# A change to a kernel

A Trainium2 kernel in raw Bass. Each change is traced through the code before it is run; then its result is given, and at the end why.

## The inputs

From the reference program:

~~~python
D_MODEL = 1024
BATCH = 1
SEQ = 1024
DEPTH = 1
ATTN_HEADS = 4
ATTN_QK_DIM = 64
ATTN_V_DIM = 2 * ATTN_QK_DIM
ATTN_WIDTH = ATTN_HEADS * ATTN_V_DIM
QK_COLS = ATTN_HEADS * ATTN_QK_DIM
Q_BLOCK = 128
CONV_WIDTH = D_MODEL // 4
CONV_KERNEL = 31
SSM_WIDTH = D_MODEL // 4
SSM_GROUP = 16
SSM_GROUPS = SSM_WIDTH // SSM_GROUP
SSM_STATE = 64
MIX_WIDTH = ATTN_WIDTH + CONV_WIDTH + SSM_WIDTH
IN_COLS = 4 * QK_COLS + ATTN_WIDTH + 2 * CONV_WIDTH + SSM_WIDTH
REL_BUCKETS = 32
REL_MAX_EXACT = REL_BUCKETS // 2
REL_MAX_DIST = 128
N_EXPERT_GROUPS = 4
EXPERTS_PER_GROUP = 8
N_EXPERTS = N_EXPERT_GROUPS * EXPERTS_PER_GROUP
TOP_K_IN_GROUP = 2
EXPERT_FF = D_MODEL // 2
MOE_BLOCK = 256
RMS_EPS = 1e-6
LN_EPS = 1e-5
kernel_name = "hymba_diffattn_conformer_s5_hmoe"
~~~

The reference program's inputs, by name, type and shape:

~~~text
x: float32 [1, 1024, 1024]
rel_bias: float32 [32, 4]
ln1_g: float32 [1, 1024]
w_in: float32 [1, 1024, 2304]
lam_q1: float32 [1, 64]
lam_k1: float32 [1, 64]
lam_q2: float32 [1, 64]
lam_k2: float32 [1, 64]
subln_g: float32 [1, 128]
conv_w: float32 [1, 31, 256]
conv_b: float32 [1, 256]
conv_ln_g: float32 [1, 256]
conv_ln_b: float32 [1, 256]
ssm_lam_re: float32 [1, 16, 64]
ssm_lam_im: float32 [1, 16, 64]
ssm_log_dt: float32 [1, 16]
ssm_b_re: float32 [1, 16, 64, 16]
ssm_b_im: float32 [1, 16, 64, 16]
ssm_c_re: float32 [1, 16, 16, 64]
ssm_c_im: float32 [1, 16, 16, 64]
ssm_d: float32 [1, 256]
ssm_glu_w: float32 [1, 256, 256]
ssm_glu_b: float32 [1, 256]
w_out: float32 [1, 1024, 1024]
ln2_g: float32 [1, 1024]
group_router_w: float32 [1, 1024, 4]
group_router_b: float32 [1, 4]
expert_router_w: float32 [1, 1024, 32]
expert_router_b: float32 [1, 32]
w_gate: float32 [1, 32, 1024, 512]
w_up: float32 [1, 32, 1024, 512]
w_down: float32 [1, 32, 512, 1024]
final_g: float32 [1024]
~~~

## The kernel

This version passes the check below. Parts that the changes do not touch are left out, as marked.

~~~python
import math
from contextlib import ExitStack
import numpy as np
import concourse.bass as bass
import concourse.mybir as mybir
from concourse.mybir import ActivationFunctionType as ACT
from concourse.mybir import AluOpType as ALU
from concourse.mybir import AxisListType as AX
F32 = mybir.dt.float32
BF16 = mybir.dt.bfloat16
I32 = mybir.dt.int32
U32 = mybir.dt.uint32
P = 128
D = 1024
L = 1024
KD = D // P
NT = L // P
PROWS = 25 + 62
HEADS, DK, DV = 4, 64, 128
CH = 256
# ... lines 21 to 24 left out
NC = L // CHUNK
# ... lines 26 to 28 left out
EXPERTS, EGROUPS, EPG, FF = 32, 4, 8, 512
FK = FF // P
HALF = P // 2
MAXBLK = EXPERTS + 2 * L // HALF
EXTRA = MAXBLK - EXPERTS
AHEAD = 4
NBLK = MAXBLK + AHEAD
SLOTS = 3
SLOT = 3 * KD * FF
# ... lines 38 to 42 left out
ROUND = 12582912.0
PI = 3.1415925
CHUNKS = [(1024, "v"), (2048, "ssm"), (1280, "v"), (1792, "gate"), (1536, "a"),
# ... lines 46 to 53 left out
    return out
UNITS = units()
LAST_UNIT = {c: max(n for n, u in enumerate(UNITS) if u[0] == c) for c in range(len(CHUNKS))}
EARLY_UNITS = len(UNITS) - 2
MISC = ([("conv_to_tok", i) for i in range(4)] + [("ssm_to_ch", i) for i in range(4)]
# ... lines 59 to 65 stand in the diff
    return sum(parts(j) for j in range(k))
def tile_at(k, off):
    t, r = divmod(k - off, HEADS)
    return t if r == 0 and 0 <= t < NT else None
def unit_bank(u):
# ... lines 71 to 73 left out
def build(nc, t):
    with ExitStack() as ctx:
        def sb(name, shape, dt=F32):
            return ctx.enter_context(nc.sbuf_tensor(name, shape, dt))
        def sem(name):
            return ctx.enter_context(nc.semaphore(name))
        x2_dram = nc.dram_tensor("x2_rows", [L, D], F32, kind="Internal").ap()
        band_rows = nc.dram_tensor("band_rows", [HEADS, P, 384], F32, kind="Internal").ap()
        toep_rows = nc.dram_tensor("toep_rows", [GROUPS, GCH, 2 * P], F32, kind="Internal").ap()
        h2_dram = nc.dram_tensor("h2_rows", [L, D], F32, kind="Internal").ap()
        h2_half = h2_dram.rearrange("n (h d) -> (n h) d", h=2)
        x2_half = x2_dram.rearrange("n (h d) -> (n h) d", h=2)
        RD = sb("RD", [P, 8192])
        band = sb("band", [P, HEADS, 256])
        xr = sb("xr", [P, 1024])
        W = sb("W", [P, 40960])
# ... lines 90 to 94 left out
        RG = W[:, 32768:40960]
# ... lines 96 to 99 left out
        mixT = RD[:, :].rearrange("p (k n) -> p k n", k=KD)
# ... lines 101 to 103 left out
        x2 = RG[:, 2048:5120].rearrange("p (t n) -> p t n", t=3)
# ... lines 105 to 108 left out
        convo = RD[:, 4096:6144].rearrange("p (c n) -> p c n", c=2)
# ... lines 110 to 116 left out
        st = [RG[:, 6144:7168], RG[:, 7168:8192], RD[:, 6144:7168], RD[:, 7168:8192]]
# ... lines 118 to 121 left out
        CAR = RD[:, 0:1152].rearrange("p (a t h) -> p a t h", a=PAIRS, t=9)
        CAI = RD[:, 1152:2304].rearrange("p (a t h) -> p a t h", a=PAIRS, t=9)
        VBR = RD[:, 6144:7168].rearrange("p (a i h) -> p a i h", a=PAIRS, i=CHUNK)
        VBI = RD[:, 7168:8192].rearrange("p (a i h) -> p a i h", a=PAIRS, i=CHUNK)
        s0 = 2304
        def scratch(n):
# ... lines 128 to 130 left out
            return RD[:, s0 - n:s0]
# ... lines 132 to 152 left out
        xg = [RD[:, 512 * q:512 * q + 512] for q in range(AHEAD)]
        xgT = RD[:, 2048:2560]
        actT = RD[:, 2560:2816]
        actb = RD[:, 2816:3072]
        yb = [RD[:, 3072:3584], RD[:, 3584:4096]]
        ylast = RD[:, 4096:4608]
        ends = RD[:, 5376:5376 + EXPERTS].bitcast(I32)
        counts_i = RD[:, 5664:5671].bitcast(I32)
        cur = RD[:, 5680:5681].bitcast(U32)
        pdump = RD[:, 5690:5690 + 3 + AHEAD]
        stab = RD[:, 5408:5408 + (1 + SLOTS) * MAXBLK].bitcast(I32).rearrange("p (n b) -> p n b", n=1 + SLOTS)
        down1 = RD[:, 6144:8192].rearrange("p (k n) -> p k n", k=FK)
        upgate1 = W[:, 3 * SLOT:3 * SLOT + KD * FF].rearrange("p (k g n) -> p k g n", k=KD, g=2)
        x3 = W[:, 2 * SLOT:2 * SLOT + NT * D].rearrange("p (t n) -> p t n", t=NT)
        def slot_up(s):
            return W[:, s * SLOT:s * SLOT + KD * FF].rearrange("p (h k n) -> p h k n", h=2, k=KD // 2)
        def slot_gate(s):
            return W[:, s * SLOT + KD * FF:s * SLOT + 2 * KD * FF].rearrange("p (h k n) -> p h k n", h=2, k=KD // 2)
        def slot_down(s):
            return W[:, s * SLOT + 2 * KD * FF:(s + 1) * SLOT].rearrange("p (h k n) -> p h k n", h=2, k=FK // 2)
        r0 = 0
        def route(n):
# ... lines 175 to 177 left out
            return RD[:, r0 - n:r0]
        slot1h = route(2048).rearrange("p (r n) -> p r n", r=16)
        blk1h = route(16 * NBLK).rearrange("p (r n) -> p r n", r=16)
        bval = route(32 * NBLK).rearrange("p (r n v) -> p r n v", r=16, v=2)
        before0 = r0
# ... lines 183 to 191 left out
            RR[_name] = rr[:, _o:_o + _n]
            _o += _n
        assert _o <= 704
        def rrv(name, n=None):
# ... lines 196 to 201 stand in the diff
        pv = sb("pv", [P, PROWS])
        g1, g2k = pv[:, 0:8], pv[:, 8:16]
        g2e = sb("g2e", [P, KD])
        rw = sb("rw", [P, KD, 36])
        rbias = sb("rbias", [P, 36])
# ... lines 207 to 223 left out
        rstd2 = sb("rstd2", [P, NT])
# ... lines 225 to 235 left out
        logit = gluw[:, :, :].rearrange("p k n -> p (k n)")[:, 0:NT * 36].rearrange("p (t n) -> p t n", t=NT)
        iotai = RG[:, 0:128].bitcast(I32)
        iotaf = sb("iotaf", [P, P])
        padrow = sb("padrow", [P, 1])
        toki = RG[:, 128:136].bitcast(I32)
        tokf = sb("tokf", [P, NT])
        tabi = sb("tabi", [P, NBLK], U32)
        tabg = xr[:, 0:NBLK]
        psum = ctx.enter_context(nc.psum_tensor("psum", [P, 8, 512], F32))
        def bank(i):
            return psum[:, i, :]
# ... lines 247 to 317 left out
        misc_ev = sem("misc_ev")
# ... lines 319 to 326 left out
        x2_ok = sem("x2_ok")
# ... lines 328 to 330 left out
        h2_ok = sem("h2_ok")
        h2_out = sem("h2_out")
        h2T_ps = sem("h2T_ps")
        h2T_half = sem("h2T_half")
        h2T_ok = sem("h2T_ok")
        lg_ps = sem("lg_ps")
        lg_ok = sem("lg_ok")
        gd_ok = sem("gd_ok")
        ge_ok = sem("ge_ok")
        mm_ok = sem("mm_ok")
        rank_ps = sem("rank_ps")
# ... lines 342 to 347 stand in the diff
        cur_c = sem("cur_c")
        ex_cu = sem("ex_cu")
        ex_cd = sem("ex_cd")
        ex_xT = sem("ex_xT")
# ... lines 352 to 371 left out
        g2x = g2e[:, :].rearrange("p (h c) -> p c h", h=2).unsqueeze(3)
        fgb = band[:, :, :].rearrange("p h n -> p (h n)")
        def bc(ap, shape):
            return ap.to_broadcast(shape)
# ... lines 376 to 399 left out
        set_loads = [
# ... lines 401 to 403 left out
            (rbias[:, 0:4], t["group_router_b"].to_broadcast([P, EGROUPS])),
            (rbias[:, 4:36], t["expert_router_b"].to_broadcast([P, EXPERTS])),
# ... lines 406 to 410 left out
        def _(sp):
            def load_chunk(c):
# ... lines 413 to 419 left out
                for q in range(4):
                    col = base + CH * (q % 2) + DK * (q // 2)
                    sp.dma_start(win[:, c % 3, :, DK * q:DK * q + DK], rows[:, :, col:col + DK]).then_inc(win_in[c % 3], 16)
# ... lines 423 to 429 left out
            sp.dma_start(band_rows, bc(brow[:, :].unsqueeze(1), [HEADS, P, 384])).then_inc(band_dram, 16)
# ... lines 431 to 450 left out
            def load_up(p):
                sp.dma_start(slot_up(p % SLOTS), t["w_up"][0, expert(p)].rearrange("(h p k) n -> p h k n", h=2, p=P)).then_inc(wug_in[p % SLOTS], 16)
            def load_gate(p):
                sp.dma_start(slot_gate(p % SLOTS), t["w_gate"][0, expert(p)].rearrange("(h p k) n -> p h k n", h=2, p=P)).then_inc(wug_in[p % SLOTS], 16)
            def load_down(p):
                sp.dma_start(slot_down(p % SLOTS), t["w_down"][0, expert(p)].rearrange("(h p k) n -> p h k n", h=2, p=P)).then_inc(wd_in[p % SLOTS], 16)
# ... lines 457 to 468 left out
            for i in range(NT):
                sp.wait_ge(x2_ok, 2 * i + 2)
                sp.dma_start(x2_dram[i * P:(i + 1) * P, :], x2[:, i % 3, :]).then_inc(x2_out[i % 3], 16)
                if i + 2 < NT:
                    load_x(i + 2)
                sp.wait_ge(h2_ok, i + 1)
                sp.dma_start(h2_dram[i * P:(i + 1) * P, :].rearrange("p (k n) -> p k n", k=KD),
                             mixT[:, :, i * P:(i + 1) * P]).then_inc(h2_out, 16)
# ... lines 477 to 480 left out
                    load_gate(1)
                    load_down(1)
                    sp.dma_start(fgb, t["final_g"].rearrange("(o d) -> o d", o=1).to_broadcast([P, D])).then_inc(fg_in, 16)
            load_up(2)
            load_gate(2)
            for s in range(3):
                sp.wait_ge(x2_out[s], 16 * ((NT - 1 - s) // 3 + 1))
            load_down(2)
            sp.wait_ge(idx_ok, 1)
            def last_of(p):
                return sp.value_load(ends[0:1, p:p + 1], min_val=1, max_val=MAXBLK)
            gone = {}
            for p in range(SLOTS, EXPERTS + 1):
                if p < EXPERTS:
                    gone[p] = last_of(p - SLOTS)
# ... lines 496 to 498 left out
                if p > SLOTS:
# ... lines 500 to 509 left out
        def _(pool):
            n = [0]
            def link(ins):
                n[0] += 1
                ins.then_inc(pool_c, 1)
                pool.wait_ge(pool_c, n[0])
            link(pool.memset(ident[:, :], 0.0))
            pool.affine_select(out=ident[:, :], in_=ident[:, :], compare_op=ALU.not_equal, fill=1.0, base=0,
# ... lines 518 to 532 left out
            link(pool.tensor_copy(iotaf[:, :], iotai[:, :]))
            link(pool.tensor_copy(tokf[:, :], toki[:, :]))
            link(pool.tensor_scalar(padrow[:, :], tokf[:, 0:1], float(HALF), None, ALU.is_ge))
            pool.tensor_scalar(padrow[:, :], padrow[:, :], 4.0 * L, None, ALU.add).then_inc(const_ok, 1)
            pool.wait_ge(band_in, 16)
            for h in range(HEADS):
                pool.affine_select(out=band[:, h, :], in_=band[:, h, :], compare_op=ALU.is_ge, fill=NEG / SCALE,
# ... lines 540 to 542 left out
            pool.tensor_tensor(uc, uc, bc(dbc.rearrange("p (g h) -> p g h", h=GCH).unsqueeze(2), [P, GROUPS, CHUNK, GCH]), ALU.mult).then_inc(ud_ok, 1)
# ... lines 544 to 546 left out
            for k in range(SCAN_STEPS):
                d = 1 << k
                w = [P, PAIRS, NC - d]
                pr = bc(PDR[:, k, :].unsqueeze(2), w)
                pi = bc(PDI[:, k, :].unsqueeze(2), w)
# ... lines 552 to 557 left out
                pool.tensor_tensor(a[0], a[0], a[1], ALU.subtract)
# ... lines 559 to 567 left out
            def head_scale(i):
# ... lines 569 to 571 left out
                o = mixT[:, 0:HEADS, i * P:(i + 1) * P]
                pool.tensor_tensor(o, o, bc(hrstd[:, :, i].unsqueeze(2), [P, HEADS, DV]), ALU.mult).then_inc(head_o, 1)
            for k in range(ITERS):
                i = tile_at(k, 7)
                if i is not None:
                    head_scale(i)
                i = tile_at(k, 13)
                if i is not None:
                    pool.wait_ge(ms2v_ok, i + 1)
                    pool.tensor_tensor(rstd2[:, i:i + 1], ms2v[:, i:i + 1], mhalf[:, 0:1], ALU.pow).then_inc(rstd2_ok, 1)
            pool.wait_ge(tab_ps, 1)
            pool.wait_ge(h2_out, 16 * NT)
            def gather(b):
                pool.indirect_dma_start(xg[b % AHEAD], None, h2_half,
                                        bass.IndirectOffsetOnAxis(ap=tabi[:, b:b + 1], axis=0),
                                        bounds_check=2 * L - 1, oob_is_err=False).then_inc(gather_in[b % AHEAD], 16)
            def add_rows(rows, y, done):
                pool.indirect_dma_start(x2_half, bass.IndirectOffsetOnAxis(ap=rows, axis=0), y, None,
                                        bounds_check=2 * L - 1, oob_is_err=False, compute_op=ALU.add).then_inc(done, 16)
            def block_io(b):
                pool.wait_ge(ex_xT, b + 1)
                gather(b + AHEAD)
                if b:
                    pool.wait_ge(ex_ye, b)
# ... lines 596 to 604 stand in the diff
                block_io(b)
            more = pool.value_load(counts_i[0:1, 0:1], min_val=0, max_val=EXTRA)
            def extra(k):
                if k < EXTRA:
                    with pool.If(more > k):
                        block_io(EXPERTS + k)
# ... lines 611 to 613 left out
            pool.tensor_copy(cur[:, 0:1], tabi[:, bass.ds(more + (EXPERTS - 1), 1)]).then_inc(cur_c, 1)
            got = [pool.value_load(counts_i[0:1, 1 + n:2 + n], min_val=16, max_val=16 * MAXBLK) for n in range(AHEAD + 2)]
# ... lines 616 to 629 left out
        def _(act):
            n = [0]
            def link(ins):
                n[0] += 1
                ins.then_inc(act_c, 1)
                act.wait_ge(act_c, n[0])
# ... lines 636 to 647 left out
            def evac(u):
                _, kind, i = UNITS[u]
                src = bank(unit_bank(u))
# ... lines 651 to 683 left out
            for i in range(4):
                act.wait_ge(uT_ps, i + 1)
                act.activation(UT[:, 4 * i:4 * i + 4, :].rearrange("p g c -> p (g c)"), bank(i), ACT.Copy).then_inc(uT_ev, 1)
            for i in range(4):
                act.wait_ge(wi_ps, i + 1)
                dst = (WinR, WinI)[i // 2]
                act.activation(dst[:, 4 * (i % 2):4 * (i % 2) + 4, :].rearrange("p a s -> p (a s)"), bank(i), ACT.Copy).then_inc(wi_ev, 1)
# ... lines 691 to 700 left out
            for i in range(4):
                act.wait_ge(vin_ps, i + 1)
                dst = (XR, XI)[i // 2]
                act.activation(dst[:, 4 * (i % 2):4 * (i % 2) + 4, 1:NC],
                               bank(i % 2).rearrange("p (a c) -> p a c", a=4)[:, :, 0:NC - 1], ACT.Copy).then_inc(vin_ev, 1)
# ... lines 706 to 712 left out
            def misc(n):
                kind, i = MISC[n]
                act.wait_ge(misc_ps, n + 1)
                src = bank(misc_bank(n))
                if kind == "conv_to_tok":
                    act.activation(convt[:, 2 * i:2 * i + 2, :].rearrange("p t n -> p (t n)"), src, ACT.Copy).then_inc(misc_ev, 1)
                elif kind == "ssm_to_ch":
                    c, jh = i // 2, i % 2
                    to = gT[:, c, :].rearrange("p (n j) -> p j n", j=CHUNK)[:, 4 * jh:4 * jh + 4, :]
                    act.activation(to, src.rearrange("p (j n) -> p j n", j=4), ACT.Copy).then_inc(misc_ev, 1)
                elif kind == "conv_to_ch":
                    c, half = i // 2, i % 2
                    z = convo[:, c, 512 * half:512 * half + 512]
                    act.activation(z, src, ACT.Identity, bias=lnb[:, c:c + 1], scale=lng[:, c:c + 1]).then_inc(misc_ev, 1)
                    act.wait_ge(misc_ev, n + 1)
                    act.activation(silu[:, i, :], z, ACT.Tanh, scale=0.5).then_inc(silu_t, 1)
                elif kind == "glu":
                    c, half = i // 2, i % 2
                    act.activation(glut[:, c, 512 * half:512 * half + 512], src, ACT.Tanh,
                                   bias=glub[:, c:c + 1], scale=0.5).then_inc(misc_ev, 1)
                else:
                    act.activation(mixT[:, 0:HEADS, i * P:(i + 1) * P], src.rearrange("p (h n) -> p h n", h=HEADS),
                                   ACT.Copy, scale=sg[:, 0:1]).then_inc(misc_ev, 1)
            for n_ in range(4):
                misc(n_)
# ... lines 738 to 742 left out
            for n_ in range(4, 12):
                misc(n_)
# ... lines 745 to 756 left out
            def p_evac(k, part):
# ... lines 758 to 761 left out
                act.activation(pT[k % 2][:, 4 * part:4 * part + n, :].rearrange("p k n -> p (k n)"),
                               bank(4)[:, 0:n * P], ACT.Copy).then_inc(pT_ev, 1)
            def o_evac(k):
                i, h = k // HEADS, k % HEADS
                src = bank(6)[:, 0:P]
# ... lines 767 to 770 left out
                act.activation(mixT[:, h, i * P:(i + 1) * P], src, ACT.Copy, scale=scale)
                act.activation(bank(6)[:, P:2 * P], src, ACT.Square, scale=scale, accum_out=hss[:, h, i:i + 1]).then_inc(head_ss, 1)
            act.wait_ge(conv_ok, 4)
            for k in range(ITERS):
# ... lines 775 to 789 left out
                i = tile_at(k, 8)
                if i is not None:
                    misc(FIRST_HEAD + i)
                i = tile_at(k, 12)
                if i is not None:
                    act.wait_ge(x2_ok, 2 * i + 2)
                    act.activation(mixT[:, :, i * P:(i + 1) * P], x2[:, i % 3, :].rearrange("p (c n) -> p c n", c=KD),
# ... lines 797 to 800 left out
            def tables(b):
                at = slice(b, b + 1) if isinstance(b, int) else bass.ds(b, 1)
                base = act.value_load(stab[0:1, 0, at], min_val=0, max_val=(SLOTS - 1) * SLOT)
                loads = [act.value_load(stab[0:1, 1 + n, at], min_val=1, max_val=EXPERTS) for n in range(SLOTS)]
                return base, [act.snap(v * 16) for v in loads]
            def down_copy(base, loads, used):
                for n in range(SLOTS):
# ... lines 808 to 812 left out
            def silu_gate(b):
                act.wait_ge(ex_u, b)
                act.activation(actb, bank(2)[:, 256:512], ACT.Silu).then_inc(ex_s, 1)
            def actT_evac(done):
                act.wait_ge(ex_aT, done)
                act.activation(actT, bank(1)[:, 0:256], ACT.Copy).then_inc(ex_aTe, 1)
            def y_evac(y, src, b, down, s, scat, done):
                gate = tabg[:, b:b + 1] if isinstance(b, int) else tabg[:, bass.ds(b, 1)]
# ... lines 821 to 824 left out
            def step(j, s):
# ... lines 826 to 831 left out
                if not (isinstance(b, int) and b == 0):
                    y_evac(yb[1 - s], bank(4 + (1 - s)), prev, b, 1 - s,
# ... lines 834 to 836 left out
            act.wait_ge(idx_ok, 1)
            for b in range(4):
                step(b // 2, b % 2)
            with act.Fori(2, EXPERTS // 2) as j:
# ... lines 841 to 843 left out
            def extra(k):
                if k < EXTRA:
                    with act.If(more > k):
                        step((EXPERTS + k) // 2, k % 2)
# ... lines 848 to 850 left out
            y_evac(ylast, bank(6), act.snap(more + (EXPERTS - 1)), act.snap(more + EXPERTS), 0, None, tail_y)
# ... lines 852 to 857 left out
        def _(pe):
            pe.wait_ge(const_ok, 1)
            chunk_seen = [-1]
            def unit(u, k0=0, nk=KD):
                c, kind, i = UNITS[u]
                if chunk_seen[0] != c:
                    chunk_seen[0] = c
                    before = [4 if CHUNKS[b][1] == "qk" else 1 for b in range(c % 3, c + 1, 3)]
                    pe.wait_ge(win_in[c % 3], 16 * sum(before))
# ... lines 867 to 875 left out
                out = bank(unit_bank(u))
                for k in range(k0, k0 + nk):
                    first, last = k == 0, k == KD - 1
                    if kind == "ssm":
                        ins = pe.matmul(out[:, 0:WCH], hT[:, k, i:L:CHUNK], w[:, k, :], start=first, stop=last)
# ... lines 881 to 889 left out
            pe.transpose(psum[:, 7, 0:PROWS], prow, ident[0:PROWS, 0:PROWS]).then_inc(pv_ps, 1)
            for i in range(NT):
# ... lines 892 to 894 left out
                for k in range(KD):
                    ins = pe.transpose(psum[:, 2 * (i % 2) + k // 4, P * (k % 4):P * (k % 4) + P],
                                       xt[:, i, k * P:(k + 1) * P], ident[:, :])
# ... lines 898 to 905 left out
            pe.transpose(psum[:, 1, 0:16], lrow[0:16, :], ident[0:16, 0:16])
            pe.transpose(psum[:, 1, 128:256], crow[:, 0, :], ident[:, :])
            pe.transpose(psum[:, 1, 256:384], crow[:, 1, :], ident[:, :]).then_inc(lrow_ps, 1)
# ... lines 909 to 911 left out
            for g in range(GROUPS):
                ins = pe.transpose(psum[:, g // 4, P * (g % 4):P * (g % 4) + P],
                                   uc[:, g].rearrange("p i h -> p (i h)"), ident[:, :])
# ... lines 915 to 917 left out
            for r, vb in enumerate((VBR, VBI)):
                for a in range(PAIRS):
# ... lines 920 to 922 left out
                    ins = pe.transpose(psum[:, b, P * (a % 4):P * (a % 4) + P],
                                       vb[:, a].rearrange("p i h -> p (i h)"), ident[:, :])
# ... lines 925 to 952 left out
            def misc(n):
                kind, i = MISC[n]
                if n >= 12:
                    pe.wait_ge(misc_ev, n)
                elif n >= 2:
                    pe.wait_ge(misc_ev, n - 1)
                out = bank(misc_bank(n))
                if kind == "conv_to_tok":
                    for k in range(4):
                        tt, c = 2 * i + k // 2, k % 2
                        ins = pe.transpose(out[:, P * k:P * k + P], convo[:, c, tt * P:(tt + 1) * P], ident[:, :])
                elif kind == "ssm_to_ch":
                    pe.wait_ge(gelu_ok, 1)
                    c, jh = i // 2, i % 2
                    for k in range(4):
                        ins = pe.transpose(out[:, P * k:P * k + P], yc[:, 4 * jh + k, c * P:(c + 1) * P], ident[:, :])
                elif kind == "conv_to_ch":
                    pe.wait_ge(ln_ok, 1)
                    c, half = i // 2, i % 2
                    for k in range(4):
                        ins = pe.transpose(out[:, P * k:P * k + P], convt[:, 4 * half + k, c * P:(c + 1) * P], ident[:, :])
                elif kind == "glu":
                    c, half = i // 2, i % 2
                    for k in range(2):
                        ins = pe.matmul(out, gluw[:, k, c * P:(c + 1) * P], gT[:, k, 512 * half:512 * half + 512],
                                        start=k == 0, stop=k == 1)
# ... lines 979 to 985 stand in the diff
            pe.wait_ge(conv_ev, 2)
            for n_ in range(4):
                misc(n_)
            pe.wait_ge(scan_ok, 1)
# ... lines 990 to 1003 left out
            for n_ in range(4, 12):
                misc(n_)
# ... lines 1006 to 1022 left out
            def turn(k, part):
# ... lines 1024 to 1028 left out
                for c in range(4 * part, min(4 * part + 4, i + 1)):
                    ins = pe.transpose(bank(4)[:, P * (c % 4):P * (c % 4) + P], p1[k % 3][:, c * P:(c + 1) * P], ident[:, :])
                ins.then_inc(pT_ps, 1)
            def times_v(k):
# ... lines 1033 to 1036 left out
                for c in range(i + 1):
                    ins = pe.matmul(bank(6)[:, 0:P], pT[k % 2][:, c, :], vtok[:, c, h * DV:(h + 1) * DV],
                                    start=c == 0, stop=c == i)
                ins.then_inc(o_ps, 1)
            def fill(k, part):
                if k < 4:
                    unit(EARLY_UNITS + k // 2, 4 * (k % 2) + 2 * part, 2)
                elif 8 <= k < 8 + 4 * NT:
# ... lines 1045 to 1051 left out
                    if part == 0 and own and half == 0:
                        pe.wait_ge(misc_ev, FIRST_HEAD + i + 1)
                    if part == 0 and not own and 2 * i + half:
                        pe.wait_ge(x2_ok, 2 * i + half)
                    for q in range(2):
                        c = (0 if own else 4) + 2 * part + q
                        ins = pe.matmul(bank(7), mixT[:, c, i * P:(i + 1) * P], wout[:, c, 512 * half:512 * half + 512],
# ... lines 1059 to 1078 stand in the diff
                    ins = pe.matmul(bank(5)[:, 0:36], h2T[:, c, :], rw[:, c, :], start=c == 0, stop=c == KD - 1)
                ins.then_inc(lg_ps, 1)
            for k in range(ITERS):
                if k < NI:
                    scores(k)
# ... lines 1084 to 1090 left out
                    times_v(k - 3)
                if k < 2:
                    misc(12 + 2 * k)
                    misc(13 + 2 * k)
                i = tile_at(k, 8)
# ... lines 1096 to 1105 stand in the diff
            pe.wait_ge(const_ok, 3)
            pe.matmul(bank(0)[:, 0:256], tri[:, :], mbf[:, :, :].rearrange("p t n -> p (t n)"), start=True, stop=False)
            for s in range(1, NT):
                pe.matmul(bank(0)[:, 32 * s:256], onesb[:, :], mbf[:, 0:NT - s, :].rearrange("p t n -> p (t n)"),
                          start=False, stop=s == NT - 1)
            for i in range(NT):
                ins = pe.matmul(bank(1)[:, 0:32], onesb[:, :], mbf[:, i, :], start=i == 0, stop=i == NT - 1)
            ins.then_inc(rank_ps, 1)
            for r in range(16):
                if r % 8 == 0:
                    pe.wait_ge(tab_ok, r // 8 + 1)
# ... lines 1117 to 1122 stand in the diff
                    ins = pe.transpose(bank(0)[:, P * c:P * c + P], xg[q].rearrange("p (n k) -> p k n", k=4)[:, c, :], ident[:, :])
                ins.then_inc(ex_xT, 1)
            def slot_base(b):
                at = slice(b, b + 1) if isinstance(b, int) else bass.ds(b, 1)
                return pe.value_load(stab[0:1, 0, at], min_val=0, max_val=(SLOTS - 1) * SLOT)
            def up_gate(base, part):
                for k in range(4 * part, 4 * part + 4):
                    x = xgT[:, P * (k % 4) + HALF * (k // 4):P * (k % 4) + HALF * (k // 4) + HALF]
                    near = W[:, bass.ds(base + FF * k, 2 * KD * FF)].rearrange("p (g n) -> p g n", g=2)[:, :, 0:FF // 2]
                    pe.matmul(bank(2)[0:HALF].rearrange("p (g n) -> p g n", g=2), x, near, start=k == 0, stop=k == KD - 1)
                    ins = pe.matmul(bank(2)[HALF:P], x, upgate1[:, k].rearrange("p g n -> p (g n)"), start=k == 0, stop=k == KD - 1)
                return ins
            def aT(a):
                pe.wait_ge(ex_a, a)
                for c in range(2):
                    ins = pe.transpose(bank(1)[:, P * c:P * c + P], actb.rearrange("p (n k) -> p k n", k=2)[:, c, :], ident[:, :])
# ... lines 1139 to 1150 left out
            def step(j, q):
# ... lines 1152 to 1163 left out
                if not first:
                    aT(b)
                pe.wait_ge(ex_cu, full)
                up_gate(base, 1).then_inc(ex_u, 1)
# ... lines 1168 to 1175 stand in the diff
                for q in range(4):
                    step(j, q)
            more = pe.value_load(counts_i[0:1, 0:1], min_val=0, max_val=EXTRA)
            def extra(k):
                if k < EXTRA:
                    with pe.If(more > k):
                        step((EXPERTS + k) // 4, k % 4)
# ... lines 1183 to 1185 left out
            total, last = pe.snap(more + EXPERTS), pe.snap(more + (EXPERTS - 1))
            aT(total)
            down(bank(6), last, total, None)
        @block.vector
        def _(dve):
            n = [0]
            def link(ins):
                n[0] += 1
                ins.then_inc(dve_c, 1)
                dve.wait_ge(dve_c, n[0])
# ... lines 1196 to 1202 left out
            def hT_evac(i):
                dve.wait_ge(xT_ps, i + 1)
                for b in range(2):
                    dve.tensor_tensor(hT[:, 4 * b:4 * b + 4, i * P:(i + 1) * P],
                                      bank(2 * (i % 2) + b).rearrange("p (k n) -> p k n", k=4),
                                      bc(g1[:, 4 * b:4 * b + 4].unsqueeze(2), [P, 4, P]), ALU.mult).then_inc(hT_ok, 1)
# ... lines 1209 to 1226 left out
            link(dve.tensor_tensor(lam[:, 0:1], lam[:, 3:4], lam[:, 2:3], ALU.subtract))
            dve.tensor_scalar(lam[:, 1:2], lam[:, 0:1], LAM_INIT, None, ALU.subtract).then_inc(lam_ok, 1)
# ... lines 1229 to 1231 left out
            link(dve.tensor_scalar(sv[:, 10, :], sv[:, 9, :], 1.0 / (2.0 * math.pi), ROUND, ALU.mult, ALU.add))
            link(dve.tensor_scalar(sv[:, 10, :], sv[:, 10, :], ROUND, None, ALU.subtract))
# ... lines 1234 to 1246 left out
            link(dve.tensor_scalar(sv[:, 15, :], PWR[:, 1, :], 1.0, None, ALU.subtract))
# ... lines 1248 to 1252 left out
            link(dve.tensor_tensor(sv[:, 21, :], sv[:, 18, :], sv[:, 19, :], ALU.subtract))
            dve.tensor_tensor(sv[:, 22, :], sv[:, 20, :], sv[:, 13, :], ALU.mult)
            link(dve.tensor_tensor(sv[:, 23, :], sv[:, 21, :], sv[:, 13, :], ALU.mult))
            def cmul(outr, outi, ar, ai, br, bi, t1, t2, t3, t4, neg=False):
# ... lines 1257 to 1260 left out
                dve.tensor_tensor(outr, t1, t2, ALU.add if neg else ALU.subtract)
                link(dve.tensor_tensor(outi, t3, t4, ALU.subtract if neg else ALU.add))
# ... lines 1263 to 1265 left out
            for base in (1, 2, 4):
                w = [P, base, PAIRS]
                cmul(PWR[:, base + 1:2 * base + 1, :], PWI[:, base + 1:2 * base + 1, :],
                     bc(PWR[:, base:base + 1, :], w), bc(PWI[:, base:base + 1, :], w),
# ... lines 1270 to 1277 left out
            cmul(BBR, BBI, bc(sv[:, 22, :].unsqueeze(2), w), bc(sv[:, 23, :].unsqueeze(2), w), bre, bim, *tb)
# ... lines 1279 to 1284 left out
            cmul(VBR, VBI, bc(RVR.rearrange("p t a -> p a t").unsqueeze(3), w), bc(RVI.rearrange("p t a -> p a t").unsqueeze(3), w),
                 bc(BBR.unsqueeze(2), w), bc(BBI.unsqueeze(2), w), *tv)
            dve.tensor_copy(sv[:, 20, :], sv[:, 22, :]).then_inc(vb_ok, 1)
            cmul(CAR[:, :, 1:9, :], CAI[:, :, 1:9, :],
                 bc(PWR[:, 1:9, :].rearrange("p t a -> p a t").unsqueeze(3), w),
                 bc(PWI[:, 1:9, :].rearrange("p t a -> p a t").unsqueeze(3), w),
                 bc(CAR[:, :, 0:1, :], w), bc(CAI[:, :, 0:1, :], w), *tv, neg=True)
# ... lines 1292 to 1298 left out
            for j in range(TAPS - 1, -1, -1):
                s = TAPS - 1 - j
                for c in range(2):
# ... lines 1302 to 1304 left out
                    else:
                        dve.wait_ge(tap_c, 2 * s - 1 + c)
                        ins = dve.scalar_tensor_tensor(acc[:, s:L], convh[:, c, 0:L - s], convw[:, c, j:j + 1],
                                                       acc[:, s:L], ALU.mult, ALU.add)
                    ins.then_inc(tap_c if s < TAPS - 1 else conv_ps, 1)
            dve.wait_ge(misc_ev, 4)
# ... lines 1311 to 1317 left out
            def y_add(half):
                dve.wait_ge(y_ps, half + 1)
                for r in range(2):
                    src = bank(2 * r + half).rearrange("p (g j h) -> p j g h", g=4, j=CHUNK)
# ... lines 1322 to 1327 left out
            for i in range(NT):
                ins = dve.tensor_scalar(convt[:, i, :], convt[:, i, :], lnmv[:, i, 0:1], lnr[:, i:i + 1],
                                        ALU.subtract, ALU.mult)
# ... lines 1331 to 1339 left out
            def stats(k, m):
# ... lines 1341 to 1354 left out
                if far:
                    link(dve.tensor_reduce(st_[:, 1:2], S[:, 0:far], AX.X, ALU.max))
                    ins = dve.scalar_tensor_tensor(st_[:, 2:3], st_[:, 1:2], -SCALE, st_[:, 0:1], ALU.mult, ALU.min)
                ins.then_inc(nm_ok, 1)
            def combine(k):
                nk = (k // HEADS + 1) * P
                both = smx[:, k % 2]
                dve.wait_ge(e_ok, 2 * k + 2)
                if nk > 256:
                    link(dve.tensor_tensor(both[:, :, 4:5], both[:, :, 4:5], both[:, :, 5:6], ALU.add))
                link(dve.reciprocal(rl[:, k % 8, :].unsqueeze(2), both[:, :, 4:5]))
                link(dve.scalar_tensor_tensor(both[:, 0, 6:7], rl[:, k % 8, 1:2], lam[:, 1:2], both[:, 0, 4:5], ALU.mult, ALU.mult))
                a, b = p1[k % 3][:, 0:nk], p2[k % 2][:, 0:nk]
                dve.scalar_tensor_tensor(a, b, both[:, 0, 6:7], a, ALU.mult, ALU.add).then_inc(p_ok, 1)
            def x2_half(i, half):
                cols = slice(512 * half, 512 * half + 512)
                dve.wait_ge(proj_ps, 2 * i + half + 1)
                if half == 0:
                    dve.wait_ge(xa_in[i % 2], 16 * (i // 2 + 1))
# ... lines 1374 to 1380 stand in the diff
                dve.tensor_tensor(h2T[:, 4 * b:4 * b + 4, :], bank(5).rearrange("p (k n) -> p k n", k=4),
                                  bc(g2k[:, 4 * b:4 * b + 4].unsqueeze(2), [P, 4, P]), ALU.mult).then_inc((h2T_half, h2T_ok)[b], 1)
            for k in range(ITERS):
                for half in range(2):
                    i = tile_at(k, 10 + 2 * half)
                    if i is not None:
                        x2_half(i, half)
                i = tile_at(k, 13)
# ... lines 1389 to 1394 left out
                if k == 3:
                    dve.wait_ge(misc_ev, FIRST_HEAD)
                    gl = RG[:, 2048:4096]
                    link(dve.tensor_scalar(gl, gl, 0.5, 0.5, ALU.mult, ALU.add))
                    dve.tensor_tensor(RD[:, 6144:8192], RG[:, 4096:6144], gl, ALU.mult).then_inc(ssm_ok, 1)
                    dve.wait_ge(ssm_ok, 1)
                i = tile_at(k, 7)
# ... lines 1402 to 1405 left out
                    combine(k - 1)
                i = tile_at(k, 13)
                if i is not None:
                    dve.wait_ge(rstd2_ok, i + 1)
# ... lines 1410 to 1422 stand in the diff
            dve.wait_ge(h2_out, 16 * NT)
            dve.wait_ge(const_ok, 4)
            g8, mx8, e8, me8 = (rrv(x, 64).rearrange("p (t n) -> p t n", t=NT) for x in ("g8", "mx8", "e8", "me8"))
            gi8 = rrv("gi8").bitcast(U32).rearrange("p (t n) -> p t n", t=NT)
# ... lines 1427 to 1437 left out
            link(dve.tensor_copy(g8[:, :, 0:4], logit[:, :, 0:4]))
# ... lines 1439 to 1443 left out
            dve.tensor_tensor(gdif, logit[:, :, 0:4], bc(mx8[:, :, 0:1], [P, NT, 4]), ALU.subtract)
            for r in range(2):
                ins = dve.tensor_scalar(tokv[:, 8 * r:8 * r + 8], tokf[:, :], 2.0, 2.0 * L * r - 4.0 * L, ALU.mult, ALU.add)
            link(ins)
            link(dve.tensor_copy(gix.unsqueeze(2), gi8[:, :, 0:1]))
            link(dve.tensor_tensor(goh, bc(gix.unsqueeze(2), [P, NT, 4]), bc(iotaf[:, 0:4].unsqueeze(1), [P, NT, 4]), ALU.is_equal))
            es4 = esel.rearrange("p (t g n) -> p t g n", t=NT, g=4)
            link(dve.tensor_tensor(es4, logit[:, :, 4:36].rearrange("p t (g n) -> p t g n", g=4),
                                   bc(goh.unsqueeze(3), [P, NT, 4, 8]), ALU.mult))
            link(dve.tensor_reduce(e8, es4.rearrange("p t g n -> p t n g"), AX.X, ALU.add))
# ... lines 1454 to 1456 left out
            dve.tensor_tensor(edif.unsqueeze(2), me8[:, :, 1:2], me8[:, :, 0:1], ALU.subtract).then_inc(gd_ok, 1)
# ... lines 1458 to 1460 left out
            for r in range(2):
                link(dve.tensor_copy(idx[:, r, :].unsqueeze(2), ei8[:, :, r:r + 1]))
                link(dve.scalar_tensor_tensor(idx[:, r, :], idx[:, r, :], float(EGROUPS), gix, ALU.mult, ALU.add))
            idx16 = idx.rearrange("p r t -> p (r t)")
            link(dve.tensor_tensor(MM, bc(idx16.unsqueeze(2), [P, 16, 32]), bc(iotaf[:, 0:32].unsqueeze(1), [P, 16, 32]), ALU.is_equal))
            dve.tensor_tensor(mbf, MM[:, 0:8, :], MM[:, 8:16, :], ALU.add).then_inc(mm_ok, 1)
            dve.wait_ge(ge_ok, 1)
            dve.tensor_reduce(gsum, gexp, AX.X, ALU.add)
# ... lines 1469 to 1473 left out
            dve.tensor_copy(RK[:, :, :].rearrange("p t n -> p (t n)"), bank(0)[:, 0:256])
            cnt, nb, bend, bs, ones = (ovt[:, 32 * q:32 * q + 32] for q in range(5))
            dve.memset(ones, 1.0)
            link(dve.tensor_copy(cnt, bank(1)[:, 0:32]))
            link(dve.tensor_scalar(nb, cnt, HALF / 2 - 0.5, 1.0 / HALF, ALU.add, ALU.mult))
            link(dve.tensor_scalar(nb, nb, ROUND, ROUND, ALU.add, ALU.subtract))
            link(dve.tensor_scalar(nb, nb, 1.0, None, ALU.max))
            link(dve.tensor_tensor_scan(bend, ones, nb, 0.0, ALU.mult, ALU.add))
            link(dve.tensor_tensor(bs, bend, nb, ALU.subtract))
            RK2 = RK[:, :, :]
            link(dve.scalar_tensor_tensor(RK2, bc(bs.unsqueeze(1), [P, NT, 32]), float(HALF), RK2, ALU.mult, ALU.add))
# ... lines 1485 to 1487 left out
            link(dve.tensor_reduce(row, MP, AX.X, ALU.add))
            link(dve.tensor_scalar(stp, row, HALF / 2 - 0.5, 1.0 / HALF, ALU.subtract, ALU.mult))
            link(dve.tensor_scalar(stp, stp, ROUND, ROUND, ALU.add, ALU.subtract))
            link(dve.scalar_tensor_tensor(slot, stp, -float(HALF), row, ALU.mult, ALU.add))
            gates = gate.rearrange("p r t -> p (r t)")
            for r in range(2):
                c = slice(8 * r, 8 * r + 8)
                dve.tensor_tensor(slot1h[:, c, 0:HALF], bc(slot[:, c].unsqueeze(2), [P, 8, HALF]), bc(iotaf[:, 0:HALF].unsqueeze(1), [P, 8, HALF]), ALU.is_equal)
                dve.tensor_tensor(slot1h[:, c, HALF:P], bc(slot[:, c].unsqueeze(2), [P, 8, HALF]), bc(iotaf[:, 0:HALF].unsqueeze(1), [P, 8, HALF]), ALU.is_equal)
# ... lines 1497 to 1533 stand in the diff
                loads = [dve.value_load(stab[0:1, 1 + n, at], min_val=1, max_val=EXPERTS) for n in range(SLOTS)]
                return base, [dve.snap(v * 32) for v in loads]
            def act_mul(done):
                dve.wait_ge(ex_s, done)
                dve.tensor_tensor(actb, bank(2)[:, 0:256], actb, ALU.mult).then_inc(ex_a, 1)
            def step(j, s):
# ... lines 1540 to 1546 left out
                for n in range(SLOTS):
                    dve.wait_ge(wug_in[n], loads[n])
                if not first:
                    dve.wait_ge(ex_u, b)
                src = W[:, bass.ds(base, 2 * KD * FF)].rearrange("p (g k n) -> p g k n", g=2, k=KD)[:, :, :, FF // 2:FF]
                dst = upgate1.rearrange("p k g n -> p g k n")
                dve.tensor_copy(dst[:, :, 0:4], src[:, :, 0:4]).then_inc(ex_cu, 1)
                dve.wait_ge(ex_xT, b1)
                dve.tensor_tensor(xgT.rearrange("p (c h n) -> p c h n", c=4, h=2), bank(0).rearrange("p (c h n) -> p c h n", c=4, h=2),
                                  bc(g2x, [P, 4, 2, HALF]), ALU.mult).then_inc(ex_xTe, 1)
                dve.tensor_copy(dst[:, :, 4:8], src[:, :, 4:8]).then_inc(ex_cu, 1)
            step(0, 0)
            step(0, 1)
            with dve.Fori(1, EXPERTS // 2) as j:
                for s in range(2):
                    step(j, s)
            more = dve.value_load(counts_i[0:1, 0:1], min_val=0, max_val=EXTRA)
            def extra(k):
                if k < EXTRA:
                    with dve.If(more > k):
                        step((EXPERTS + k) // 2, k % 2)
# ... lines 1568 to 1570 left out
            act_mul(dve.snap(more + EXPERTS))
# ... lines 1572 to 1592 left out
def kernel(**inputs):
# ... lines 1594 to 1602 left out
    t["out"] = nc.dram_tensor("out", (1, L, D), F32, kind="ExternalOutput").ap()
# ... lines 1604 to 1606 left out
~~~

## The check

Each version is built for the chip and then run in the instruction-level simulator with its race detector on. The run must end, and the outputs must be finite and agree with the reference within bounds. A version can fail by a data race, a semaphore race, a deadlock, NaN or inf, wrong values, a read of memory that it has not written, or a refusal by the build. The simulator fills memory that was never written with NaN and refuses most reads of bytes that still belong to an earlier tile.

## Change 1, to the kernel above

~~~diff
--- before.py
+++ after.py
@@ -59,7 +59,7 @@
         + [("conv_to_ch", i) for i in range(4)] + [("glu", i) for i in range(4)] + [("head", i) for i in range(NT)])
 FIRST_HEAD = MISC.index(("head", 0))
 NI = HEADS * NT
-ITERS = 4 * (NT - 1) + 18
+ITERS = 4 * (NT - 1) + 16
 def parts(k):
     return 1 if k // HEADS < 4 else 2
 def parts_before(k):
@@ -196,6 +196,7 @@
             return RR[name]
         mbf = route(128).bitcast(BF16).rearrange("p (t n) -> p t n", t=NT)
         ovt = route(448)
+        col = ovt[:, 204:214]
         ident = sb("ident", [P, P])
         tri = sb("tri", [P, P], BF16)
         onesb = sb("onesb", [P, P], BF16)
@@ -342,6 +343,9 @@
         tab_ok = sem("tab_ok")
         tab_ps = sem("tab_ps")
         idx_ok = sem("idx_ok")
+        ids_ok = sem("ids_ok")
+        col_ok = sem("col_ok")
+        col_ps = sem("col_ps")
         wug_in = [sem(f"wug_in{i}") for i in range(SLOTS)]
         wd_in = [sem(f"wd_in{i}") for i in range(SLOTS)]
         gather_in = [sem(f"gather_in{i}") for i in range(AHEAD)]
@@ -596,9 +600,10 @@
                     if b >= 2:
                         pool.wait_ge(scat_out[b % 2], 16 * (b // 2))
                     add_rows(tabi[:, b - 1:b], yb[(b - 1) % 2], scat_out[(b - 1) % 2])
-            pool.wait_ge(idx_ok, 1)
+            pool.wait_ge(ids_ok, 1)
             for b in range(AHEAD):
                 gather(b)
+            pool.wait_ge(idx_ok, 1)
             for s in range(3):
                 pool.wait_ge(x2_out[s], 16 * ((NT - 1 - s) // 3 + 1))
             for b in range(EXPERTS):
@@ -979,7 +984,7 @@
                 else:
                     pe.wait_ge(head_o, i + 1)
                     if i >= 2:
-                        pe.wait_ge(h2T_ok, i - 1)
+                        pe.wait_ge(lg_ok, i - 1)
                     for h in range(HEADS):
                         ins = pe.transpose(out[:, P * h:P * h + P], mixT[:, h, i * P:(i + 1) * P], ident[:, :])
                 ins.then_inc(misc_ps, 1)
@@ -1059,20 +1064,19 @@
                                         start=c == 4, stop=c == 3)
                     if own and part == 1:
                         ins.then_inc(proj_ps, 1)
-            def h2_turn(i, b):
+            def x2_turn(i, b):
                 if b == 0:
-                    pe.wait_ge(h2_ok, i + 1)
+                    pe.wait_ge(x2_ok, 2 * i + 2)
                     pe.wait_ge(misc_ev, FIRST_HEAD + min(i + 2, NT))
                 else:
                     pe.wait_ge(h2T_half, i + 1)
                 if i:
                     pe.wait_ge(lg_ok, i)
                 for c in range(4):
-                    ins = pe.transpose(bank(5)[:, P * c:P * c + P], mixT[:, 4 * b + c, i * P:(i + 1) * P], ident[:, :])
+                    ins = pe.transpose(bank(5)[:, P * c:P * c + P], x2[:, i % 3, P * (4 * b + c):P * (4 * b + c) + P], ident[:, :])
                 ins.then_inc(h2T_ps, 1)
             def logits(i):
                 pe.wait_ge(h2T_ok, i + 1)
-                pe.wait_ge(misc_ev, FIRST_HEAD + min(i + 3, NT))
                 if i == 0:
                     pe.wait_ge(rw_in, 32)
                 for c in range(KD):
@@ -1096,10 +1100,10 @@
                 if i is not None:
                     misc(FIRST_HEAD + i)
                 for b in range(2):
-                    i = tile_at(k, 14 + b)
+                    i = tile_at(k, 13 + b)
                     if i is not None:
-                        h2_turn(i, b)
-                i = tile_at(k, 17)
+                        x2_turn(i, b)
+                i = tile_at(k, 15)
                 if i is not None:
                     logits(i)
             pe.wait_ge(mm_ok, 1)
@@ -1117,6 +1121,11 @@
                 ins = pe.matmul(bank(2)[:, 0:2 * NBLK], slot1h[:, r, :], bval[:, r].rearrange("p n v -> p (n v)"),
                                 start=r == 0, stop=r == 15)
             ins.then_inc(tab_ps, 1)
+            pe.wait_ge(col_ok, 1)
+            for n_ in range(1 + SLOTS):
+                ins = pe.matmul(bank(7)[0:1, MAXBLK * n_:MAXBLK * (n_ + 1)], col[0:MAXBLK, n_:n_ + 1], ident[0:MAXBLK, 0:MAXBLK],
+                                start=True, stop=True)
+            ins.then_inc(col_ps, 1)
             def xT(q, got):
                 pe.wait_ge(gather_in[q], got)
                 for c in range(4):
@@ -1168,8 +1177,8 @@
                 xT((q + 1) % AHEAD, got)
                 if not first:
                     down(bank(4 + (1 - q % 2)), prev, b, None if isinstance(freed, int) and freed <= 0 else freed)
+            xT(0, 16)
             pe.wait_ge(idx_ok, 1)
-            xT(0, 16)
             for b in range(4):
                 step(0, b)
             with pe.Fori(1, EXPERTS // 4) as j:
@@ -1374,7 +1383,7 @@
                     if i >= 3:
                         dve.wait_ge(x2_out[i % 3], 16 * (i // 3))
                 dve.tensor_tensor(x2[:, i % 3, cols], bank(7), xa[:, i % 2, cols], ALU.add).then_inc(x2_ok, 1)
-            def h2_turned(i, b):
+            def x2_turned(i, b):
                 dve.wait_ge(h2T_ps, 2 * i + b + 1)
                 if i and b == 0:
                     dve.wait_ge(lg_ok, i)
@@ -1410,13 +1419,13 @@
                     dve.tensor_scalar(mixT[:, :, i * P:(i + 1) * P], x2[:, i % 3, :].rearrange("p (c n) -> p c n", c=KD),
                                       rstd2[:, i:i + 1], None, ALU.mult).then_inc(h2_ok, 1)
                 for b in range(2):
-                    i = tile_at(k, 14 + b)
+                    i = tile_at(k, 13 + b)
                     if i is not None:
-                        h2_turned(i, b)
-                i = tile_at(k, 17)
+                        x2_turned(i, b)
+                i = tile_at(k, 15)
                 if i is not None:
                     dve.wait_ge(lg_ps, i + 1)
-                    dve.tensor_tensor(logit[:, i, :], bank(5)[:, 0:36], rbias[:, :], ALU.add).then_inc(lg_ok, 1)
+                    dve.scalar_tensor_tensor(logit[:, i, :], bank(5)[:, 0:36], rstd2[:, i:i + 1], rbias[:, :], ALU.mult, ALU.add).then_inc(lg_ok, 1)
             for s in range(3):
                 dve.wait_ge(x2_out[s], 16 * ((NT - 1 - s) // 3 + 1))
             dve.wait_ge(lg_ok, NT)
@@ -1497,37 +1506,38 @@
                 link(dve.tensor_tensor(blk1h[:, c], bc(stp[:, c].unsqueeze(2), [P, 8, NBLK]), bc(iotaf[:, 0:NBLK].unsqueeze(1), [P, 8, NBLK]), ALU.is_equal))
                 dve.tensor_tensor(bval[:, c, :, 0], blk1h[:, c], bc(tokv[:, c].unsqueeze(2), [P, 8, NBLK]), ALU.mult)
                 dve.tensor_tensor(bval[:, c, :, 1], blk1h[:, c], bc(gates[:, c].unsqueeze(2), [P, 8, NBLK]), ALU.mult).then_inc(tab_ok, 1)
+            below = ovt[:, 170:202]
+            pos, third = col[:, 4:5], col[:, 5:6]
+            link(dve.tensor_scalar(below, bend, tokf[:, 0:1], None, ALU.is_le))
+            link(dve.tensor_reduce(pos, below, AX.X, ALU.add))
+            link(dve.tensor_scalar(pos, pos, float(EXPERTS - 1), None, ALU.min))
+            dve.tensor_scalar(third, pos, 1.0, 1.0 / SLOTS, ALU.subtract, ALU.mult)
+            dve.tensor_scalar(col[:, 2:3], pos, 1.0, 1.0 / SLOTS, ALU.add, ALU.mult)
+            link(dve.tensor_scalar(col[:, 3:4], pos, 1.0 / SLOTS, None, ALU.mult))
+            dve.tensor_scalar(third, third, ROUND, ROUND, ALU.add, ALU.subtract)
+            link(dve.tensor_scalar(col[:, 2:4], col[:, 2:4], ROUND, ROUND, ALU.add, ALU.subtract))
+            dve.tensor_scalar(col[:, 2:4], col[:, 2:4], 1.0, None, ALU.max)
+            dve.tensor_scalar(col[:, 1:2], third, 1.0, None, ALU.add)
+            link(dve.scalar_tensor_tensor(third, third, -float(SLOTS), pos, ALU.mult, ALU.add))
+            dve.tensor_scalar(col[:, 0:1], third, float(SLOT), None, ALU.mult).then_inc(col_ok, 1)
+            dve.wait_ge(tab_ps, 1)
+            tab = bank(2)[:, 0:2 * NBLK].rearrange("p (n v) -> p v n", v=2)
+            both = RD[:, 0:2 * NBLK].rearrange("p (n b) -> p n b", n=2)
+            link(dve.tensor_scalar(both[:, 1, :], tab[:, 0, :], padrow[:, 0:1], None, ALU.add))
+            link(dve.tensor_scalar(both[:, 0, :], both[:, 1, :], 2.0 * L - 0.5, -2.0 * L, ALU.is_ge, ALU.mult))
+            dve.tensor_tensor(tabi[:, :], both[:, 0, :], both[:, 1, :], ALU.add).then_inc(ids_ok, 1)
             nn = ovt[:, 160:166]
             dve.tensor_tensor(nn[:, 0:4], bc(bend[:, 31:32], [P, 4]), iotaf[:, 0:4], ALU.subtract)
             link(dve.scalar_tensor_tensor(nn[:, 4:6], iotaf[:, 2:4], -1.0, bc(bend[:, 31:32], [P, 2]), ALU.mult, ALU.add))
             dve.tensor_scalar(nn[:, 0:4], nn[:, 0:4], 7.0 - 1.5, 0.25, ALU.add, ALU.mult)
             link(dve.tensor_scalar(nn[:, 4:6], nn[:, 4:6], 2.0 - 0.5, 0.5, ALU.add, ALU.mult))
             link(dve.tensor_scalar(nn, nn, ROUND, ROUND, ALU.add, ALU.subtract))
-            pos, third = ovt[:, 170:170 + MAXBLK], ovt[:, 240:240 + MAXBLK]
-            lds = ovt[:, 310:310 + 2 * MAXBLK].rearrange("p (n b) -> p n b", n=2)
-            before = RD[:, before0:before0 + MAXBLK * EXPERTS].rearrange("p (b n) -> p b n", b=MAXBLK)
-            link(dve.tensor_tensor(before, bc(bend.unsqueeze(1), [P, MAXBLK, EXPERTS]), bc(iotaf[:, 0:MAXBLK].unsqueeze(2), [P, MAXBLK, EXPERTS]), ALU.is_le))
-            link(dve.tensor_reduce(pos, before, AX.X, ALU.add))
-            link(dve.tensor_scalar(pos, pos, float(EXPERTS - 1), None, ALU.min))
             dve.tensor_copy(ends, bend)
             dve.tensor_scalar(counts_i[:, 1:7], nn, 16.0, None, ALU.mult)
             dve.tensor_scalar(counts_i[:, 0:1], bend[:, 31:32], float(EXPERTS), None, ALU.subtract)
-            link(dve.tensor_scalar(third, pos, 1.0, 1.0 / SLOTS, ALU.subtract, ALU.mult))
-            link(dve.tensor_scalar(third, third, ROUND, ROUND, ALU.add, ALU.subtract))
-            dve.tensor_scalar(stab[:, 1, :], third, 1.0, None, ALU.add)
-            link(dve.scalar_tensor_tensor(third, third, -float(SLOTS), pos, ALU.mult, ALU.add))
-            dve.tensor_scalar(stab[:, 0, :], third, float(SLOT), None, ALU.mult)
-            dve.tensor_scalar(lds[:, 0, :], pos, 1.0, 1.0 / SLOTS, ALU.add, ALU.mult)
-            link(dve.tensor_scalar(lds[:, 1, :], pos, 1.0 / SLOTS, None, ALU.mult))
-            link(dve.tensor_scalar(lds, lds, ROUND, ROUND, ALU.add, ALU.subtract))
-            link(dve.tensor_scalar(stab[:, 2:4, :], lds, 1.0, None, ALU.max))
-            dve.wait_ge(tab_ps, 1)
-            tab = bank(2)[:, 0:2 * NBLK].rearrange("p (n v) -> p v n", v=2)
-            both = RD[:, 0:2 * NBLK].rearrange("p (n b) -> p n b", n=2)
-            link(dve.tensor_scalar(both[:, 1, :], tab[:, 0, :], padrow[:, 0:1], None, ALU.add))
-            link(dve.tensor_scalar(both[:, 0, :], both[:, 1, :], 2.0 * L - 0.5, -2.0 * L, ALU.is_ge, ALU.mult))
-            dve.tensor_tensor(tabi[:, :], both[:, 0, :], both[:, 1, :], ALU.add)
-            dve.tensor_copy(tabg[:, :], tab[:, 1, :]).then_inc(idx_ok, 1)
+            dve.tensor_copy(tabg[:, :], tab[:, 1, :])
+            dve.wait_ge(col_ps, 1)
+            dve.tensor_copy(stab[0:1].rearrange("p n b -> p (n b)"), bank(7)[0:1, 0:(1 + SLOTS) * MAXBLK]).then_inc(idx_ok, 1)
             def tables(b):
                 at = slice(b, b + 1) if isinstance(b, int) else bass.ds(b, 1)
                 base = dve.value_load(stab[0:1, 0, at], min_val=0, max_val=(SLOTS - 1) * SLOT)
~~~

### Trace

1. The diff in order.
 - `ITERS` goes from 46 to 44.
 - `col = ovt[:, 204:214]` is a new name inside `ovt`.
 - New semaphores: `ids_ok`, `col_ok`, `col_ps`.
 - Pool: the first four gathers wait for `ids_ok`; `idx_ok` is waited for afterwards.
 - PE `misc` for heads: `h2T_ok` becomes `lg_ok`, at `i - 1`.
 - PE `x2_turn` transposes `x2` instead of `mixT` into bank 5; `logits` loses its `misc_ev` wait. Offsets 14, 15, 17 become 13, 14, 15.
 - PE: four matmuls of `col` against `ident` into bank 7, partition 0; `xT(0, 16)` moves above the `idx_ok` wait.
 - DVE: `x2_turned` moves likewise; the logit evacuation multiplies by `rstd2`.
 - DVE tables: the block table is computed one block per partition, `tabi` signals `ids_ok`, and `stab[0:1]` is copied from bank 7 with `idx_ok`.

2. Trip count. The last offset is 15 with i = 7, so k = 28 + 15 = 43. `range(44)` reaches it. `rstd2` and `h2_ok` for tile 7 are at k = 41.

3. Does the moved scale keep the logits? `rstd2[:, i:i+1]` is one value per token, and tokens are the partitions of `bank(5)[:, 0:36]`. The sum over channels of x2·g2·rw, times `rstd2`, plus `rbias`, is the old formula up to fp32 rounding. The operation has one PSUM input, one SBUF tensor and one SBUF pointer scalar, which is legal. DVE waited for `rstd2_ok` at `i + 1` two iterations earlier.

4. Can `x2` be overwritten while PE transposes it? Slot i % 3 is next written by `x2_half(i + 3, 0)` at k = 4i + 22. DVE has passed `dve.wait_ge(h2T_ps, 2 * i + b + 1)` for both halves at 4i + 13 and 4i + 14. For reading, `pe.wait_ge(x2_ok, 2 * i + 2)` covers both halves, written at 4i + 10 and 4i + 12.

5. Bank 5 and the head transposes. `misc_bank` is not printed; suppose it gives heads this bank.
 - Tile 0: head 1 is issued at k = 12, `x2_turn(0, 0)` at 13 waits for `FIRST_HEAD + 2`, so heads 0 and 1 are evacuated. Logits follow at 15, and head 2 at 16 waits for `lg_ok` 1, signalled by DVE at k = 15.
 - Tile 3: the turns are at 25 and 26, logits at 27, and head 5 at 28 waits for `lg_ok` 4.
 - Tile 7: the turns are at 41 and 42, logits at 43; `min(9, 8)` caps the wait at 8 heads.
 
 The removed wait in `logits` covered head i + 2 at 4i + 16, which used to precede logits at 4i + 17 and now follows it. Each wait is met by an earlier iteration, or by earlier work of the same one, so no cycle appears in the printed lines. `h2T` reuse stays behind `dve.wait_ge(lg_ok, i)`.

6. Early gathers. `xg` covers RD columns 0 to 2047, the place suggested for `slot1h`, and `both` uses columns 0 to 135. The last read of `both` is the `tabi` write that increments `ids_ok`. DVE passed `tab_ps` before it, so PE has finished with the one-hots. The gathers read `h2_half`, and Pool has already waited for `h2_out` at 128. `tabg` reads bank 2 later, and PE rewrites bank 2 only inside `step`, after `idx_ok`. Early `xT` writes bank 0, whose `RK` copy precedes `tab_ok`.

7. The new table arithmetic. MAXBLK = 32 + 2048 / 64 = 64. `tokf[:, 0:1]` is the partition number, as `padrow` uses it, so `below` gives `bend <= b` on partition b, as before. Columns 0 to 3 are the base, round((pos−1)/3)+1, max(round((pos+1)/3), 1) and max(round(pos/3), 1), in the old order. SLOT is 12288, so bases are 0, 12288 and 24576, small integers times a power of two that an identity matmul should carry. Both `third` and columns 2 to 4 are linked before use.

8. The matmuls have K = 64, M = 1, N = 64, and fill 4 × 64 = 256 columns of bank 7, inside one bank. Each `start=True` clears bits but not data, as the Trainium skill's PSUM page states, so four disjoint finished groups survive. `col` at 204 to 213 misses `nn` (160 to 165), `below` (170 to 201) and `bend` (64 to 95). `col_ok` is on the last column write. Every printed table read takes partition 0, so filling only `stab[0:1]` suffices.

9. Cycle check at the end. DVE signals `col_ok` before waiting for `tab_ps`; PE signals `tab_ps`, then takes `col_ok`. `xT(0, 16)` needs a gather that needs only `ids_ok`, so PE reaches `idx_ok`, which needs only DVE and `col_ps`. No deadlock here.

10. Who orders each reader of the new `stab` write? PE and ACT have `wait_ge(idx_ok, 1)` before their steps. What of DVE itself? Formerly the last `stab` write was `link(dve.tensor_scalar(stab[:, 2:4, :], ...))`, and later links followed. `link` increments `dve_c` and waits, so DVE's sequencer knew the table was complete. Now the write is `dve.tensor_copy(stab[0:1]..., bank(7)...).then_inc(idx_ok, 1)` with no link and no wait after it. Next come only definitions, then `step(0, 0)`.

11. In that step `tables` must run before `dve.wait_ge(wug_in[n], loads[n])`, because it supplies `loads`. It does `dve.value_load(stab[0:1, 0, at], ...)`, a register load by the sequencer. The PSUM page warns that the sequencer waits only for prior instructions to be dispatched, not completed, and the Vector page warns that DRAIN does not make a same-engine read after write safe. The load can therefore overtake the copy. The `wug_in` waits come after the load, and so does the `ex_xT` wait, which PE can now meet before `idx_ok` anyway.

12. Could seven unprinted lines at the head of `step` wait for `idx_ok`? They are untouched by the diff, and the old code gave them no need to. The printed waits close nothing. `counts_i` and `ends` are also unlinked now, but `more` is loaded after the whole loop, and SP reads `ends` after `idx_ok`, which follows both writes on DVE.

13. Weighing. The pipeline shift, the early gathers and the bank 7 transpose close on their own lines. The open place is DVE's load of `stab` directly behind its own unawaited write, with the removed links as the lost order. The race detector should meet this at the first DVE expert step, before a stale base or load count could give wrong values or an out-of-range register. The forecast is a data race; the remaining doubt is a wait in the unprinted head of `step`.

Verdict before the run: it fails with a data race (chance of passing: 30 in 100).

### Result

The version failed with a data race.

~~~text
RaceCondition: Single-core race (core 0)
WRITE(W) without proper synchronization with prior op READ(W) which is PE instruction #1310, but this WRITE is only synchronized with PE instructions through #1309. The current op is SDMA packets on HWDGE queue of SP (qSPDynamicHW) engines 0,1,2,3,4,5,6,7,8,9,10,11,12,13,14,15 (#81 on engine 0).
Prior Instruction I-6620 :  PE Matmult wait:S[lg_ok]>=7 out=[dt.float32@psum_set+2560:[[4096, 128], [1, 128]]] in=[dt.float32@ident_set:[[128, 128], [1, 128]], dt.float32@W_set+35840:[[40960, 128], [1, 128]]] start_tensor_calc=True stop_tensor_calc=True is_transpose=True tile_size=(128, 128) tile_position=(0, 0) 
Current Instruction I-167 :  SP DMACopy wait:S[x2_out2]>=32 out=[dt.float32@W_set+32768:[[40960, 128], [2048, 2], [1, 2048]]] in=[dt.float32@in_w_down_set+8388608:[[2048, 128], [262144, 2], [1, 2048]]] queue=qSPDynamicHW mode=Copy oob_is_err=True cce_op=AluOpType.bypass single_packet=False ant_dge_precooked=True  update:S[wd_in2]+=16
~~~

## Trying a fix

SP's `load_down(2)` writes W columns 32768 to 36863. PE #1310, waiting for `lg_ok` 7, is the first transpose of `x2_turn(7, 0)`: it reads columns 35840 to 35967, in `x2` slot 7 % 3 = 1, at 34816 + 1024. The change moved this read from `mixT` to `x2`; SP still waits only for `h2_ok` and `x2_out`, which cover neither. Step 4 checked only DVE's overwrites. Tile 6, in slot 0, is exposed too. SP must wait until all 16 turns are complete: `h2T_ps` at 2 * NT, just before `load_down(2)`, leaves the earlier loads free. Tile 5's slot 2 lies at `upgate1`, behind DVE's `lg_ok` wait. Step 10's unawaited `stab` copy also needs DVE's own `idx_ok` wait before the table loads.

~~~diff
--- before.py
+++ after.py
@@ -490,4 +490,5 @@
             for s in range(3):
                 sp.wait_ge(x2_out[s], 16 * ((NT - 1 - s) // 3 + 1))
+            sp.wait_ge(h2T_ps, 2 * NT)
             load_down(2)
             sp.wait_ge(idx_ok, 1)
@@ -1539,4 +1540,5 @@
             dve.wait_ge(col_ps, 1)
             dve.tensor_copy(stab[0:1].rearrange("p n b -> p (n b)"), bank(7)[0:1, 0:(1 + SLOTS) * MAXBLK]).then_inc(idx_ok, 1)
+            dve.wait_ge(idx_ok, 1)
             def tables(b):
                 at = slice(b, b + 1) if isinstance(b, int) else bass.ds(b, 1)
~~~

`h2T_ps` rises once per turn, two turns for each of 8 tiles, so 16 is reached exactly after PE's last read of `x2`. No turn needs slot 2's down weights, so the wait closes no cycle. DVE's `idx_ok` wait follows its own increment and orders `stab`, `counts_i` and `ends` before its loads. No space is added. What remains is a second fault in the unrun expert phase, such as an overlap in unprinted `route` offsets. Chance of passing: 82 in 100.

The patched version passed the check.

The message and the pass show that SP lacked an order behind PE's turns of tile 7. The patch cures that; it was not run on a chip. It gives up overlapping `load_down(2)` with tile 7's turns; `lg_ok` at `NT` would also serve. "SP still waits only for `h2_ok` and `x2_out`" is false: SP also waits for `x2_ok`. "Tile 6, in slot 0, is exposed too" is false as well: DVE waits for `lg_ps` at 7, which PE signals after both turns of tile 6, before it signals `h2_ok` for tile 7, and SP waits for that `h2_ok`. The message agrees, since it counts the write as ordered behind PE through #1309. The need for the `idx_ok` wait rests on the unprinted head of `step`, and no run tested it alone.

## Why change 1 failed

The deciding rule comes from the code's address map: a DMA may overwrite a buffer only when it is ordered, directly or through other engines, after the completion of every earlier read of those bytes. Before the change PE read `mixT`, outside `W`, so the waits for DVE's scaling read and the DRAM copies sufficed. A chip would be exposed too: the Trainium skill's architecture page calls unsynced access to one memory a real hazard. No run on a chip showed corrupted logits.

The trace in hindsight. Right outcome by a wrong cause. The trace was decided by steps 10 and 11, DVE's load of `stab`; the message names SP's weight load over `x2`. Step 4, "Slot i % 3 is next written by `x2_half(i + 3, 0)`", is false for tiles 5, 6 and 7, which have no tile i + 3: slots 0 and 1 are next written by `load_down(2)`. Step 13, "The pipeline shift, the early gathers and the bank 7 transpose close on their own lines", is false for the shift. Step 13, "The race detector should meet this at the first DVE expert step", is false: it stopped at the weight load. The `stab` hazard stays likely, unreported; the patched version closes it with `dve.wait_ge(idx_ok, 1)`. Step 5 assumed the unprinted `misc_bank`, step 12 the unprinted head of `step`.

To carry over. When an engine is switched to reading a different buffer, list every view that aliases that buffer, later weight slots included, and check that each later write over it, by a DMA or an engine, is ordered after the new reads and not only after the old ones.
